# A change to a kernel

A Trainium2 kernel in Tile. Each change is traced through the code before it is run; then its result is given, and at the end why.

## The inputs

From the reference program:

~~~python
D_MODEL = 1024
BATCH = 1
SEQ = 1024
DEPTH = 2
D_MIX = 2 * D_MODEL
EPS = 1e-6
A_WIDTH = D_MIX // 2
A_HEAD_DIM = 64
A_Q_HEADS = A_WIDTH // A_HEAD_DIM
A_KV_HEADS = 4
A_GROUP = A_Q_HEADS // A_KV_HEADS
A_KV_WIDTH = A_KV_HEADS * A_HEAD_DIM
WINDOW = 128
A_BLOCK = 128
B_WIDTH = D_MIX // 4
B_HEADS = 4
B_DK = B_WIDTH // (2 * B_HEADS)
B_DV = B_WIDTH // B_HEADS
B_QK_WIDTH = B_HEADS * B_DK
B_GATE_RANK = 16
B_GATE_TAU = 16.0
B_CHUNK = 16
C_WIDTH = D_MIX // 4
C_GROUP_CH = 16
C_GROUPS = C_WIDTH // C_GROUP_CH
C_STATE = 64
PROJ_SIZES = (A_WIDTH, A_KV_WIDTH, A_KV_WIDTH, A_WIDTH,
              B_QK_WIDTH, B_QK_WIDTH, B_WIDTH, B_GATE_RANK, B_WIDTH,
              C_WIDTH, C_WIDTH)
PROJ_COLS = sum(PROJ_SIZES)
kernel_name = "hybrid_swa_gla_s5_parallel_heads"
_drawn_inputs = setup_inputs
def setup_inputs(seed: int = 0) -> dict:
    key = jax.random.key(seed)
    ks = jax.random.split(key, 24)
    L, D = DEPTH, D_MODEL
    nrm = lambda k, shape, s: jax.random.normal(k, shape, jnp.float32) * s
    n_idx = jnp.arange(C_STATE, dtype=jnp.float32)
    return {
        "x": nrm(ks[0], (BATCH, SEQ, D), 1.0),
        "c": nrm(ks[1], (BATCH, D), 1.0),
        "w_mod": nrm(ks[2], (L, D, 3 * D), D ** -0.5),
        "b_mod": nrm(ks[3], (L, 3 * D), 0.02),
        "g_pre": 1.0 + nrm(ks[4], (L, D), 0.02),
        "g_post": 1.0 + nrm(ks[5], (L, D), 0.02),
        "w_in": nrm(ks[6], (L, D, PROJ_COLS), D ** -0.5),
        "attn_sinks": nrm(ks[7], (L, A_Q_HEADS), 0.5),
        "gla_w_alpha": nrm(ks[8], (L, B_GATE_RANK, B_QK_WIDTH), B_GATE_RANK ** -0.5),
        "gla_b_alpha": nrm(ks[9], (L, B_QK_WIDTH), 0.1),
        "gla_norm_g": 1.0 + nrm(ks[10], (L, B_WIDTH), 0.02),
        "s5_a_re": -0.5 + nrm(ks[11], (L, C_GROUPS, C_STATE), 0.01),
        "s5_a_im": math.pi * n_idx + nrm(ks[12], (L, C_GROUPS, C_STATE), 0.01),
        "s5_log_dt": jax.random.uniform(ks[13], (L, C_GROUPS), jnp.float32, math.log(1e-3), math.log(1e-1)),
        "s5_b_re": nrm(ks[14], (L, C_GROUPS, C_STATE, C_GROUP_CH), (2 * C_GROUP_CH) ** -0.5),
        "s5_b_im": nrm(ks[15], (L, C_GROUPS, C_STATE, C_GROUP_CH), (2 * C_GROUP_CH) ** -0.5),
        "s5_c_re": nrm(ks[16], (L, C_GROUPS, C_GROUP_CH, C_STATE), (2 * C_STATE) ** -0.5),
        "s5_c_im": nrm(ks[17], (L, C_GROUPS, C_GROUP_CH, C_STATE), (2 * C_STATE) ** -0.5),
        "s5_d": nrm(ks[18], (L, C_WIDTH), 1.0),
        "s5_w_glu": nrm(ks[19], (L, C_WIDTH, C_WIDTH), C_WIDTH ** -0.5),
        "s5_b_glu": nrm(ks[20], (L, C_WIDTH), 0.02),
        "w_out": nrm(ks[21], (L, D_MIX, D), D_MIX ** -0.5),
    }
def setup_inputs(seed=0):
    import zlib
    import numpy as np
    out = dict(_drawn_inputs(seed))
    spreads = {}
    factors = {'g_post': 3.472,
     'gla_norm_g': 6.077,
     's5_a_re': 64.0,
     's5_log_dt': 30.672,
     's5_b_re': 31.8,
     's5_b_im': 31.048,
     's5_c_re': 30.648,
     's5_c_im': 29.6,
     's5_b_glu': 64.0,
     'attn_sinks': 6.368,
     's5_a_im': 8.0}
    for name, (base, spread) in spreads.items():
        noise = np.random.default_rng([zlib.crc32(name.encode()), seed]).standard_normal(out[name].shape)
        drawn = base * np.exp(spread * noise) if base else spread * noise
        out[name] = __import__('jax').numpy.asarray(drawn.astype(out[name].dtype))
    for name, factor in factors.items():
        out[name] = (out[name] * factor).astype(out[name].dtype)
    return out
~~~

## The kernel

This version passes the check below. Parts that the changes do not touch are left out, as marked.

~~~python
import math
from collections import deque
from contextlib import ExitStack
import numpy as np
import concourse.bass as bass
import concourse.tile as tile
from concourse import mybir
from concourse.masks import make_identity
from concourse._compat import with_exitstack
F32 = mybir.dt.float32
F32R = mybir.dt.float32r
BF16 = mybir.dt.bfloat16
U8 = mybir.dt.uint8
I32 = mybir.dt.int32
AF = mybir.ActivationFunctionType
ALU = mybir.AluOpType
AX = mybir.AxisListType
PSUM = bass.MemoryType.PSUM
DRAM = bass.MemoryType.DRAM
P = 128
D = 1024
S = 1024
DEPTH = 2
NT = S // P
KD = D // P
EPS = 1e-6
OFF_AQ, OFF_AK, OFF_AV, OFF_AG = 0, 1024, 1280, 1536
OFF_BQ, OFF_BK, OFF_BV, OFF_BLR, OFF_BG = 2560, 2816, 3072, 3584, 3600
OFF_CU, OFF_CG = 4112, 4624
MIX_A = (0, 1, 2, 3, 4, 5, 13, 15)
MIX_B = (8, 9, 10, 11)
MIX_C = (12, 6, 14, 7)
class Trunk:
    def __init__(self, ctx, tc, ins, out, dbg=None):
        self.ctx, self.tc, self.nc = ctx, tc, tc.nc
        self.i = ins
        self.out = out
        self.dbg = dbg or {}
    def split(self, hi, lo, src):
        self.nc.scalar.copy(hi, src)
        self.nc.vector.tensor_tensor(out=lo, in0=src, in1=hi.bitcast(F32), op=ALU.subtract)
    def setup(self):
        nc, tc, ctx = self.nc, self.tc, self.ctx
        self.cp = ctx.enter_context(tc.tile_pool(name="const", bufs=1))
        self.big = ctx.enter_context(tc.tile_pool(name="big", bufs=1))
        self.wp = ctx.enter_context(tc.tile_pool(name="wp", bufs=1))
        self.lp = ctx.enter_context(tc.tile_pool(name="lp", bufs=2))
        self.dp = ctx.enter_context(tc.tile_pool(name="dp", bufs=1, space=DRAM))
        self.ps = ctx.enter_context(tc.tile_pool(name="ps", bufs=8, space=PSUM))
        self.Hr = self.big.tile([P, 16, S], F32R, name="H")
        self.M = self.big.tile([P, 16, S], F32, name="M")
        self.ident = self.cp.tile([P, P], F32, name="ident")
        make_identity(nc, self.ident)
        self.ones = self.cp.tile([P, P], F32, name="ones")
        nc.vector.memset(self.ones, 1.0)
        self.nhalf = self.cp.tile([P, 16], F32, name="nhalf")
        nc.vector.memset(self.nhalf, -0.5)
        self.vraw = self.M[:, 14:16, :].rearrange("p a b -> p (a b)").rearrange("p (g t n) -> p g t n", g=4, t=NT)
        self.xmid = self.dp.tile([S, D], F32, name="xmid")
        self.ggd = [self.dp.tile([1, D], F32, name=f"gg{l}") for l in range(DEPTH)]
        self.ss = [self.cp.tile([P, 2, KD], F32, name=f"ss{l}") for l in range(DEPTH)]
        self.q, self.credit = deque(), 0.0
    def pool(self, name, bufs=2):
        return self.tc.tile_pool(name=name, bufs=bufs, reuse_waits="tile")
    def psum(self, name="ps"):
        tag, bufs = ("pj", 2) if name == "pj" else ("ps", 6)
        return self.ps.tile([P, 512], F32, tag=tag, name=name, bufs=bufs)
    def queue(self, name, gen, units=4):
        self.q.append([name, gen, units, units > 0])
    def prefetch(self, n=0):
        if len(self.q) > n and self.q[n][3]:
            next(self.q[n][1])
            self.q[n][3] = False
    def unit(self):
        while self.q:
            self.prefetch()
            if next(self.q[0][1], "end") != "end":
                self.q[0][2] -= 1
                if self.q[0][2] <= 2:
                    self.prefetch(1)
                return True
            self.q.popleft()
        return False
    def pump(self, n):
        self.credit += n
        while self.credit >= 1:
            if not self.unit():
                self.credit = 0.0
                return
            self.credit -= 1
    def finish(self, name=None):
        while self.q and (name is None or any(e[0] == name for e in self.q)):
            self.unit()
    def drive(self, main, rate=1.0):
        for n in main:
            self.pump(rate * (1 if n is None else n))
    def rstd(self, ss, n, w=1):
        nc = self.nc
        nc.gpsimd.tensor_scalar(out=ss, in0=ss, scalar1=1.0 / n, scalar2=EPS, op0=ALU.mult, op1=ALU.add)
        nc.gpsimd.tensor_tensor(out=ss, in0=ss, in1=self.nhalf[:, :w], op=ALU.pow)
    def mod_add(self, acc, w, k):
        if k == 0:
            self.nc.vector.tensor_scalar_mul(acc, w, self.cc[:, 0:1])
        else:
            self.nc.vector.scalar_tensor_tensor(out=acc, in0=w, scalar=self.cc[:, k:k + 1], in1=acc,
                                                op0=ALU.mult, op1=ALU.add)
    def mod_cols(self, l, j, accs):
        nc = self.nc
        bm = self.lp.tile([P, KD], F32, name="bm")
# ... lines 110 to 113 left out
        dst = self.ss[l][:, j, :]
        nc.vector.tensor_tensor(out=dst, in0=pm[:, 0:KD], in1=bm, op=ALU.add)
        if j:
            gp = self.lp.tile([P, KD], F32, name="gp")
            nc.sync.dma_start(gp, self.i["g_pre"][l].rearrange("(k p) -> p k", p=P))
            nc.vector.scalar_tensor_tensor(out=dst, in0=dst, scalar=1.0, in1=gp, op0=ALU.add, op1=ALU.mult)
    def mod_part(self, l, j):
# ... lines 121 to 128 left out
        if j < 4:
            bm = self.lp.tile([P, KD], F32, name="bm")
# ... lines 131 to 136 left out
            if j >= 2:
                gp = self.lp.tile([P, KD], F32, name="gp")
# ... lines 139 to 155 left out
    def startup(self):
        nc, i, M = self.nc, self.i, self.M
        self.cc = self.cp.tile([P, KD], F32, name="cc")
        nc.sync.dma_start(self.cc, i["c"].rearrange("o (k p) -> p (o k)", p=P))
        nc.scalar.activation(self.cc, self.cc, AF.Silu)
        def xtile(t):
            x = stage[t]
            ss = self.lp.tile([P, 1], F32, name="ss1", bufs=3)
# ... lines 164 to 177 left out
        def use(n):
            if n < NT:
                return xtile(n)
            k, j = n % KD, 2 - n // KD
            self.mod_add(acc[j], stage[n], k)
            if k == KD - 1:
                self.mod_cols(0, j, lambda k: acc[j][:, k * P:(k + 1) * P])
        acc = [M[:, 14, :], M[:, 15, :]]
        stage = [M[:, 8 + n, :] for n in range(6)]
        stage += [self.sp.tile([P, D], F32, name="stage", bufs=6) for _ in range(6)]
# ... lines 188 to 203 left out
        for sl in (slice(0, 256), slice(256, 512), slice(512, 1024)):
# ... lines 205 to 209 left out
    def prenorm(self, l, x_sb, xn, t):
        nc = self.nc
        shift, gs = self.ss[l][:, 0, :], self.ss[l][:, 1, :]
        junk = self.sp.tile([P, D], BF16, name="junk", tag="junk", bufs=1)
        ss = self.lp.tile([P, 1], F32, name="ss1", bufs=3)
        nc.scalar.activation(junk, x_sb, AF.Square, accum_out=ss)
# ... lines 216 to 218 left out
        v = self.sp.tile([P, KD, P], F32, name="hv", bufs=2)
# ... lines 220 to 234 left out
        sl = slice(t * P, (t + 1) * P)
        self.split(self.Hr[:, 0:KD, sl], self.Hr[:, KD:2 * KD, sl], v)
        yield
    def wraw(self):
        return self.wp.tile([P, 544], F32, name="wraw", tag="wraw", bufs=3)
    def wsplit(self, shape, srcs):
        nc = self.nc
        raw = self.wraw()
        hi = self.wp.tile([P, 544], F32R, name="whi", tag="whi", bufs=4)
        lo = self.wp.tile([P, 544], F32R, name="wlo", tag="wlo", bufs=4)
# ... lines 245 to 259 left out
        for half in range(2):
# ... lines 261 to 272 left out
    def proj_tok(self, l, cols, sink):
        nc = self.nc
        N = sum(n for _, n in cols)
# ... lines 276 to 289 left out
    def attn_consts(self):
        nc = self.nc
        dist = self.cp.tile([P, 2 * P], F32, name="dist")
        nc.gpsimd.iota(dist, pattern=[[-1, 2 * P]], base=P, channel_multiplier=1,
                       allow_small_or_imprecise_dtypes=True)
        nc.gpsimd.affine_select(out=dist, in_=dist, pattern=[[-1, 2 * P]], compare_op=ALU.is_ge,
                                fill=1e34, base=P, channel_multiplier=1)
        nc.gpsimd.affine_select(out=dist, in_=dist, pattern=[[1, 2 * P]], compare_op=ALU.is_ge,
                                fill=1e34, base=-1, channel_multiplier=-1)
        self.dist = dist
        self.slopes = np.exp2(-8.0 * np.arange(1, 17, dtype=np.float32) / np.float32(16)).astype(np.float32)
    def attn_layer(self, l):
        nc = self.nc
        self.sink = self.lp.tile([P, 16], F32, name="sink")
        nc.sync.dma_start(self.sink, self.i["attn_sinks"][l:l + 1, :].to_broadcast([P, 16]))
        nc.gpsimd.tensor_scalar(out=self.sink, in0=self.sink, scalar1=-1.0, scalar2=1.0, op0=ALU.mult, op1=ALU.mult)
        self.kd = self.ap.tile([P, 2, S], F32R, name="kd", bufs=1)
        self.vg = self.ap.tile([P, NT, P], F32R, name="vg", bufs=1)
    def proj_av(self, l):
        nc = self.nc
        self.lr = self.lp.tile([P, NT, 16], F32, name="lr", bufs=1)
        def sink(pj, t):
            nc.scalar.mul(self.vraw[:, :, t, :], pj[:, 0:256].rearrange("p (g n) -> p g n", g=4), 0.5)
            nc.vector.tensor_copy(self.lr[:, t, :], pj[:, 256:272])
        return self.proj_tok(l, [(OFF_AV, 256), (OFF_BLR, 16)], sink)
    def proj_ak(self, l, pair):
        return self.proj_T(l, OFF_AK + pair * P,
                           lambda pj, half, ts_: self.nc.scalar.copy(self.M[:, 12 + pair, ts_], pj))
    def keys(self, g, half):
        nc = self.nc
        sl = slice(half * 512, (half + 1) * 512)
        src = self.M[64 * (g % 2):64 * (g % 2) + 64, 12 + g // 2, sl]
        for e in range(2):
            ps_ = slice(64 * e, 64 * e + 64)
            nc.scalar.copy(self.kd[ps_, 0, sl], src)
            nc.vector.tensor_tensor(out=self.kd[ps_, 1, sl], in0=src, in1=self.kd[ps_, 0, sl].bitcast(F32),
                                    op=ALU.subtract)
    def values(self, g, half):
        ts_ = slice(half * 4, half * 4 + 4)
        self.split(self.vg[:, ts_, 0:64], self.vg[:, ts_, 64:128], self.vraw[:, g, ts_, :])
    def w2(self, name):
        return self.ap.tile([P, 512], F32, name=name, tag="w2", bufs=4)
    def proj_aq(self, l, pair):
        nc = self.nc
        qs = self.qs[pair] = [self.ap.tile([P, 2, 512], F32R, name="qs", bufs=3) for _ in range(2)]
        def sink(pj, half, ts_):
            q = qs[half]
            for h in range(2):
                src = pj[64 * h:64 * h + 64, :]
                nc.scalar.mul(q[0:64, h, :], src, 0.125)
                nc.vector.scalar_tensor_tensor(out=q[64:128, h, :], in0=src, scalar=0.125,
                                               in1=q[0:64, h, :].bitcast(F32),
                                               op0=ALU.mult, op1=ALU.subtract)
        return self.proj_T(l, OFF_AQ + pair * P, sink)
    def advance(self, flight, gen=None):
        if gen is not None:
            flight.append(gen)
        for f in list(flight):
            if next(f, "end") == "end":
                flight.remove(f)
    def attention(self, l, side):
# ... lines 351 to 363 left out
        def enqueue(name):
            if name == "glu":
                self.queue(name, self.s5_glu(l), 0)
            else:
                self.queue(name, make[name[0]](l, int(name[1:])))
        def step(gen):
            if next(gen, "end") != "end":
                flight.append(gen)
        for name in ("q0", "g0", "g1"):
            enqueue(name)
        for half in range(2):
            self.keys(0, half)
            self.values(0, half)
        for pair in range(8):
# ... lines 378 to 382 left out
            bias = self.ap.tile([P, 2, 2 * P], F32, name="bias")
# ... lines 384 to 420 left out
        for _ in side:
            pass
        self.finish()
    def attn_block(self, pair, b, qs, bias):
# ... lines 425 to 427 left out
        k0 = max(b - 1, 0) * P
        n = 2 * P if b else P
        o0 = 2 * P - n
        p = self.ap.tile([P, 2, 2 * P + 1], F32, name="p", bufs=3)
# ... lines 432 to 438 left out
        st = self.ap.tile([P, 4], F32, name="st", bufs=4)
# ... lines 440 to 449 left out
        dg = self.ap.tile([P, 2, P], F32, name="dg", bufs=2)
# ... lines 451 to 454 left out
        pt = self.psum("pT")
        for kt in range(nk):
# ... lines 457 to 459 left out
        ph = self.ap.tile([P, 512], F32R, name="ph", bufs=1)
        pl = self.ap.tile([P, 512], F32R, name="pl", bufs=1)
        self.split(ph[:, 0:nk * 256], pl[:, 0:nk * 256], pt[:, 0:nk * 256])
        yield
        po = self.psum("po")
        for kt in range(nk):
# ... lines 466 to 469 left out
        t2 = self.ap.tile([64, 256], F32, name="t2", bufs=1)
        nc.scalar.copy(t2, po[64:128, 0:256])
        m = self.M[:, MIX_A[pair], b * P:(b + 1) * P]
        o = self.ap.tile([P, P], F32, name="o") if pair < 6 else m
# ... lines 474 to 476 left out
        if pair < 6:
            nc.gpsimd.tensor_tensor(out=m, in0=m, in1=o, op=ALU.mult)
    def gla_consts(self):
        nc = self.nc
        self.lmask = []
        with self.pool("gm") as gp:
            for e in range(7):
                L = 1 << e
                nb = P // (2 * L)
                m = gp.tile([P, nb, L], F32, name="gm")
                nc.gpsimd.memset(m, 1.0)
                nc.gpsimd.affine_select(out=m, in_=m, pattern=[[-2 * L, nb], [0, L]], compare_op=ALU.is_ge,
                                        fill=0.0, base=0, channel_multiplier=1)
                nc.gpsimd.affine_select(out=m, in_=m, pattern=[[2 * L, nb], [0, L]], compare_op=ALU.is_ge,
                                        fill=0.0, base=L - 1, channel_multiplier=-1)
                mu = self.cp.tile([P, nb, L], U8, name=f"lmask{e}")
                nc.gpsimd.tensor_copy(mu, m)
                self.lmask.append(mu)
    def proj_bqk(self, l, j):
        nc = self.nc
        def sink(pj, half, ts_):
            if j < 2:
                nc.scalar.mul(self.M[:, j, ts_], pj, 0.125)
            else:
                nc.scalar.copy(self.M[:, j, ts_], pj)
        return self.proj_T(l, (OFF_BQ if j < 2 else OFF_BK) + (j % 2) * P, sink)
    def proj_bv(self, l, j):
        self.vb = self.M[:, 4:8, :].rearrange("p a b -> p (a b)").rearrange("p (t n) -> p t n", t=NT)
        return self.proj_tok(l, [(OFF_BV + j * 256, 256)], lambda pj, t: self.nc.scalar.copy(
            self.vb[:, t, j * 256:(j + 1) * 256], pj[:, :256]))
    def gla(self, l):
        nc = self.nc
        i = self.i
        wa = self.lp.tile([16, 256], F32, name="wa", bufs=1)
        nc.sync.dma_start(wa, i["gla_w_alpha"][l])
        ba = self.lp.tile([P, 2], F32, name="ba", bufs=1)
        nc.sync.dma_start(ba, i["gla_b_alpha"][l].rearrange("(j p) -> p j", p=P))
        gn = self.lp.tile([P, 4], F32, name="gn", bufs=1)
        nc.sync.dma_start(gn, i["gla_norm_g"][l].rearrange("(j p) -> p j", p=P))
        nc.gpsimd.tensor_scalar(out=gn, in0=gn, scalar1=0.5, scalar2=1.0, op0=ALU.mult, op1=ALU.mult)
        self.gst = {}
        lrT = self.x4("lrT")[0:16, :]
        for h in range(2):
            pl = self.psum("plr")
            for j in range(4):
                nc.tensor.transpose(pl[0:16, j * P:(j + 1) * P], self.lr[:, h * 4 + j, :], self.ident)
            nc.vector.tensor_copy(lrT[:, h * 512:(h + 1) * 512], pl[0:16, :])
        bc = []
        for pr in range(2):
            bc.append((yield from self.gla_decay(pr, wa, ba, lrT)))
        A = [self.gla_a(pr) for pr in range(2)]
        items = [self.gla_states(pr, bc[pr]) for pr in range(2)]
        items += [self.gla_level(pr, e, bc[pr], A[pr]) for e in range(6, -1, -1) for pr in range(2)]
        yield from self.gla_diag(0, A[0])
        yield from self.gla_diag(1, A[1])
        flight = deque()
        while items or flight:
            if items:
                f = items.pop(0)
                next(f)
                flight.append(f)
            if len(flight) > 1 or not items:
                f = flight.popleft()
                if next(f, "end") != "end":
                    flight.appendleft(f)
            yield
        self.finish()
        prev = None
        for pr in range(2):
            for q in range(4):
                f = self.gla_out(pr, q, A[pr], *self.gst[pr], gn)
                next(f)
                yield
                if prev is not None:
                    for _ in prev:
                        pass
                prev = f
            if pr == 0:
                self.queue("k0", self.proj_ak(l, 0))
        for _ in prev:
            pass
    def x4(self, name):
        return self.gp.tile([P, S], F32, tag="X", name=name, bufs=5)
    def gla_decay(self, pr, wa, ba, lrT):
        nc = self.nc
        bc = self.gp.tile([P, S], F32, name="bc", bufs=2)
        for h in range(2):
            ts_ = slice(h * 512, (h + 1) * 512)
            pz = self.psum("pz")
            nc.tensor.matmul(pz, wa[:, pr * P:(pr + 1) * P], lrT[:, ts_], start=True, stop=True)
            ze = self.x4("ze")
            z, e = ze[:, 0:512], ze[:, 512:1024]
            nc.scalar.activation(z, pz, AF.Identity, bias=ba[:, pr:pr + 1])
            nc.vector.scalar_tensor_tensor(out=e, in0=z, scalar=-1.0, in1=z, op0=ALU.mult, op1=ALU.min)
            nc.scalar.activation(e, e, AF.Exp)
            nc.scalar.activation(e, e, AF.Ln, bias=1.0)
            nc.vector.scalar_tensor_tensor(out=e, in0=z, scalar=0.0, in1=e, op0=ALU.min, op1=ALU.subtract)
            for c in range(4):
                cs = slice(h * 512 + c * P, h * 512 + (c + 1) * P)
                nc.vector.tensor_tensor_scan(out=bc[:, cs], data0=self.ones, data1=e[:, c * P:(c + 1) * P],
                                             initial=0.0, op0=ALU.mult, op1=ALU.add)
            yield
        return bc
    def gla_states(self, pr, bc):
        nc, gp = self.nc, self.gp
        qT, kT = self.M[:, pr, :], self.M[:, 2 + pr, :]
        bc3 = bc.rearrange("p (c t) -> p c t", t=P)
        kt = self.x4("kt")
        kt3 = kt.rearrange("p (c t) -> p c t", t=P)
        nc.gpsimd.tensor_tensor(out=kt3, in0=bc3[:, :, P - 1:P].to_broadcast([P, NT, P]), in1=bc3, op=ALU.subtract)
        nc.scalar.activation(kt, kt, AF.Exp, scale=1.0 / 16)
        nc.vector.tensor_tensor(out=kt, in0=kt, in1=kT, op=ALU.mult)
        dec = gp.tile([P, NT], F32, name="dec", bufs=2)
        nc.scalar.activation(dec, bc3[:, :, P - 1], AF.Exp, scale=1.0 / 16)
        yield
        ktok = self.x4("ktok").rearrange("p (c t) -> p c t", t=P)
        for h in range(2):
            pk = self.psum("pk")
            for j in range(4):
                c = h * 4 + j
                nc.tensor.transpose(pk[:, j * P:(j + 1) * P], kt[:, c * P:(c + 1) * P], self.ident)
            nc.scalar.copy(ktok[:, h * 4:h * 4 + 4, :], pk.rearrange("p (c t) -> p c t", t=P))
        yield
        st = gp.tile([P, NT, P], F32, name="st", bufs=2)
        for h in range(2):
            pu = self.psum("pu")
            for j in range(4):
                c = h * 4 + j
                if c == NT - 1:
                    continue
                for e in range(2):
                    nc.tensor.matmul(pu[64 * e:64 * e + 64, j * P:(j + 1) * P], ktok[:, c, 64 * e:64 * e + 64],
                                     self.vb[:, c, (2 * pr + e) * P:(2 * pr + e + 1) * P], start=True, stop=True)
            for j in range(4):
                c = h * 4 + j
                if c == NT - 1:
                    continue
                if c == 0:
                    nc.vector.tensor_copy(st[:, 1, :], pu[:, 0:P])
                else:
                    nc.vector.scalar_tensor_tensor(out=st[:, c + 1, :], in0=st[:, c, :], scalar=dec[:, c:c + 1],
                                                   in1=pu[:, j * P:(j + 1) * P], op0=ALU.mult, op1=ALU.add)
            yield
        self.gst[pr] = st, bc
    def gla_a(self, pr):
        if pr == 0:
            return self.M[:, 12:14, :].rearrange("p a b -> p (a b)").rearrange("p (a t) -> p a t", t=P)
        return self.gp.tile([P, 16, P], F32, name="A", bufs=1)
    def gla_diag(self, pr, A):
        nc = self.nc
        qT, kT = self.M[:, pr, :], self.M[:, 2 + pr, :]
        idb = self.ident.unsqueeze(1).to_broadcast([P, 4, P])
        for q in range(4):
            pa = self.psum("pa")
            for j in range(4):
                e, c = divmod(q * 4 + j, NT)
                cs = slice(c * P, (c + 1) * P)
                nc.tensor.matmul(pa[:, j * P:(j + 1) * P], kT[64 * e:64 * e + 64, cs], qT[64 * e:64 * e + 64, cs],
                                 start=True, stop=True)
            nc.vector.tensor_tensor(out=A[:, q * 4:q * 4 + 4, :], in0=pa.rearrange("p (a t) -> p a t", t=P),
                                    in1=idb, op=ALU.mult)
            if q % 2:
                yield
    def gla_level(self, pr, e_, bc, A):
        nc = self.nc
        qT, kT = self.M[:, pr, :], self.M[:, 2 + pr, :]
        L = 1 << e_
        nb = P // (2 * L)
        X = self.x4("X")
        v = lambda T: T.rearrange("p (b h t) -> p b h t", h=2, t=L)
        Xv, Bv, qv, kv = v(X), v(bc), v(qT), v(kT)
        ref = Bv[:, :, 0, L - 1:L].to_broadcast([P, S // (2 * L), L])
        nc.gpsimd.tensor_tensor(out=Xv[:, :, 0, :], in0=ref, in1=Bv[:, :, 0, :], op=ALU.subtract)
        nc.gpsimd.tensor_tensor(out=Xv[:, :, 1, :], in0=Bv[:, :, 1, :], in1=ref, op=ALU.subtract)
        nc.scalar.activation(X, X, AF.Exp, scale=1.0 / 16)
        nc.vector.tensor_tensor(out=Xv[:, :, 0, :], in0=Xv[:, :, 0, :], in1=kv[:, :, 0, :], op=ALU.mult)
        nc.vector.tensor_tensor(out=Xv[:, :, 1, :], in0=Xv[:, :, 1, :], in1=qv[:, :, 1, :], op=ALU.mult)
        if e_ == 0:
            nc.scalar.activation(bc, bc, AF.Exp, scale=1.0 / 16)
            nc.gpsimd.tensor_tensor(out=bc, in0=bc, in1=qT, op=ALU.mult)
        yield
        for e in range(2):
            pa = self.psum("pa")
            for c in range(NT):
                xs = X[64 * e:64 * e + 64, c * P:(c + 1) * P]
                nc.tensor.matmul(pa[:, c * 64:(c + 1) * 64], xs,
                                 xs.rearrange("p (b h t) -> p b h t", h=2, t=L)[:, :, 1, :], start=True, stop=True)
            dst = A[:, e * NT:(e + 1) * NT, :].rearrange("p a (b h t) -> p a b h t", h=2, t=L)
            nc.vector.copy_predicated(dst[:, :, :, 1, :], self.lmask[e_].unsqueeze(1).to_broadcast([P, NT, nb, L]),
                                      pa.rearrange("p (a b t) -> p a b t", a=NT, t=L))
    def gla_out(self, pr, q, A, st, qe, gn):
        nc, gp = self.nc, self.gp
        if True:
            po = self.psum("po")
            for j in range(4):
                a = q * 4 + j
                e, c = divmod(a, NT)
                hd = 2 * pr + e
                dst = po[:, j * P:(j + 1) * P]
                nc.tensor.matmul(dst, A[:, a, :], self.vb[:, c, hd * P:(hd + 1) * P], start=True, stop=(c == 0))
                if c:
                    nc.tensor.matmul(dst, qe[64 * e:64 * e + 64, c * P:(c + 1) * P], st[64 * e:64 * e + 64, c, :],
                                     start=False, stop=True)
            sq = gp.tile([P, P], BF16, name="sq", bufs=1)
            ss = gp.tile([P, 4], F32, name="gss", bufs=2)
            po3 = po.rearrange("p (a t) -> p a t", t=P)
            for j in range(4):
                nc.scalar.activation(sq, po3[:, j, :], AF.Square, accum_out=ss[:, j:j + 1])
            self.rstd(ss, P, 4)
            on = self.x4("on")[:, 0:512].rearrange("p (a t) -> p a t", t=P)
            nc.vector.tensor_tensor(out=on, in0=po3, in1=ss.unsqueeze(2).to_broadcast([P, 4, P]), op=ALU.mult)
            yield
            pt = self.psum("pt")
            for j in range(4):
                nc.tensor.transpose(pt[:, j * P:(j + 1) * P], on[:, j, :], self.ident)
            hd = 2 * pr + q // 2
            m = self.M[:, MIX_B[hd], (q % 2) * 512:(q % 2 + 1) * 512]
            nc.vector.scalar_tensor_tensor(out=m, in0=pt, scalar=gn[:, hd:hd + 1], in1=m,
                                           op0=ALU.mult, op1=ALU.mult)
    def small(self, name):
        return self.st.tile([P, 64], F32, name=name, bufs=1)
    def exp_exact(self, out, x):
        v = self.nc.vector
        t, k, r = self.small("xe_t"), self.small("xe_k"), self.small("xe_r")
        ki = self.st.tile([P, 64], I32, name="xe_i", bufs=1)
        kj = self.st.tile([P, 64], I32, name="xe_j", bufs=1)
# ... lines 703 to 719 left out
        v.tensor_copy(out, t)
    def sincos(self, sn, cs, x):
        v = self.nc.vector
        k, r, h2, a, b = (self.small("sc_" + c) for c in "krhab")
# ... lines 724 to 734 left out
        def poly(t, n0):
            cf = [(-1) ** j / math.factorial(n0 + 2 * j) for j in range(1, 8)]
            v.tensor_scalar(out=t, in0=h2, scalar1=cf[-1], scalar2=None, op0=ALU.mult)
            for c in cf[-2::-1]:
                v.scalar_tensor_tensor(out=t, in0=t, scalar=c, in1=h2, op0=ALU.add, op1=ALU.mult)
# ... lines 740 to 746 left out
    def renorm(self, c, s_):
        v = self.nc.vector
        a, b = self.small("rn_a"), self.small("rn_b")
        v.tensor_tensor(out=a, in0=c, in1=c, op=ALU.mult)
        v.tensor_tensor(out=b, in0=s_, in1=s_, op=ALU.mult)
        v.tensor_tensor(out=a, in0=a, in1=b, op=ALU.add)
        v.tensor_scalar(out=a, in0=a, scalar1=-0.5, scalar2=1.5, op0=ALU.mult, op1=ALU.add)
        v.tensor_tensor(out=c, in0=c, in1=a, op=ALU.mult)
        v.tensor_tensor(out=s_, in0=s_, in1=a, op=ALU.mult)
    def square(self, co, so, c, s_):
        v = self.nc.vector
        a, b = self.small("sq_a"), self.small("sq_b")
        v.tensor_tensor(out=a, in0=c, in1=c, op=ALU.mult)
        v.tensor_tensor(out=b, in0=s_, in1=s_, op=ALU.mult)
        v.scalar_tensor_tensor(out=so, in0=c, scalar=2.0, in1=s_, op0=ALU.mult, op1=ALU.mult)
        v.tensor_tensor(out=co, in0=a, in1=b, op=ALU.subtract)
    def s5_consts(self):
        self.tab = [self.dp.tile([16, P, 4, 256], F32, name=f"s5tab{l}") for l in range(DEPTH)]
        self.turn = [self.dp.tile([P, 2, 16, P], F32, name=f"s5turn{l}") for l in range(DEPTH)]
        self.tabT = [self.dp.tile([P, 32, P], F32, name=f"s5tabT{l}") for l in range(DEPTH)]
        self.kpad = [self.dp.tile([32, 16, 15, 16], F32, name=f"s5k{l}") for l in range(DEPTH)]
        self.ud = [self.dp.tile([8, P, P], F32, name=f"s5u{c}") for c in range(4)]
        self.yd = [self.dp.tile([8, P, P], F32, name=f"s5y{c}") for c in range(4)]
        self.pold = [self.dp.tile([P, 50, 32], F32, name=f"s5p{l}") for l in range(DEPTH)]
        self.rho = self.cp.tile([P, 64], F32, name="rho")
    def s5_load(self):
        nc, i = self.nc, self.i
        self.ain = self.st.tile([64, 2, 64], F32, name="ain", bufs=1)
        nc.sync.dma_start(self.ain[:, 0, :], i["s5_a_re"].rearrange("l g p -> (l g) p"))
        nc.sync.dma_start(self.ain[:, 1, :], i["s5_a_im"].rearrange("l g p -> (l g) p"))
        self.dt = self.small("dt")
        for l in range(DEPTH):
            nc.sync.dma_start(self.dt[:, 32 * l:32 * l + 32], i["s5_log_dt"][l:l + 1, :].to_broadcast([P, 32]))
    def s5_poles(self):
        nc = self.nc
        v, g_ = nc.vector, nc.gpsimd
        st, ain, dt = self.st, self.ain, self.dt
        pa = self.psum("pa5")
# ... lines 785 to 798 left out
        W = st.tile([P, 50, 64], F32, name="W", bufs=1)
# ... lines 800 to 845 left out
    def s5_tables(self, l):
        nc = self.nc
        v, g_ = nc.vector, nc.gpsimd
        st, i = self.st, self.i
        pw = st.tile([P, 50, 32], F32, name="pw", bufs=1)
# ... lines 851 to 853 left out
        bx = [st.tile([P, 32, 16], F32, name=f"bx{j}", tag="t2", bufs=5) for j in range(2)]
# ... lines 855 to 860 left out
        bf = [st.tile([P, 32, 16], F32, name=f"bf{j}", tag="t2", bufs=5) for j in range(2)]
        tw = st.tile([P, 32, 16], F32, name="tw", tag="t2", bufs=5)
        bc = lambda t: t.unsqueeze(2).to_broadcast([P, 32, 16])
# ... lines 864 to 870 left out
        cin = st.tile([P, 4, P], F32, name="cin", bufs=1)
        nc.sync.dma_start(cin[:, :, 0:64], i["s5_c_re"][l].rearrange("(a g) c p -> (g c) a p", a=4))
        nc.sync.dma_start(cin[:, :, 64:128], i["s5_c_im"][l].rearrange("(a g) c p -> (g c) a p", a=4))
        cx = [st.tile([P, 32, 16], F32, name=f"cx{j}", tag="t2", bufs=5) for j in range(2)]
# ... lines 875 to 885 left out
        def out_tab(q, slot, t, eng):
            eng.dma_start(tabv[:, q * 4:(q + 1) * 4, slot, :], t.rearrange("p (b g) n -> p b (g n)", b=4))
        def powmul(dst, x, y, gs, pr_, pi_, k0):
            shp = [P, 8, 8, 16]
            pwr = pr_[:, k0:k0 + 8, gs].rearrange("p s g -> p g s").unsqueeze(3).to_broadcast(shp)
            pwi = pi_[:, k0:k0 + 8, gs].rearrange("p s g -> p g s").unsqueeze(3).to_broadcast(shp)
            d4 = dst.rearrange("p g (s c) -> p g s c", c=16)
            t2 = st.tile([P, 8, 8, 16], F32, name="pm_t", bufs=1)
            v.tensor_tensor(out=d4, in0=pwr, in1=x[:, gs, :].unsqueeze(2).to_broadcast(shp), op=ALU.mult)
            v.tensor_tensor(out=t2, in0=pwi, in1=y[:, gs, :].unsqueeze(2).to_broadcast(shp), op=ALU.mult)
            v.tensor_tensor(out=d4, in0=d4, in1=t2, op=ALU.add)
        def blocks(q):
            gs = slice(q * 8, q * 8 + 8)
            E = st.tile([P, 8, P], F32, name="E", bufs=2)
            powmul(E, bf[0], bf[1], gs, qr_, qi_, 0)
            yield
            O = st.tile([P, 8, P], F32, name="O", tag="t4", bufs=2)
            O2 = st.tile([P, 8, P], F32, name="O2", tag="t4", bufs=2)
# ... lines 904 to 909 left out
            G = st.tile([P, 8, P], F32, name="G", tag="t4", bufs=2)
            G2 = st.tile([P, 8, P], F32, name="G2", tag="t4", bufs=2)
# ... lines 912 to 926 left out
        tcs = st.tile([P, 2, 7, 16], F32, name="tcs", bufs=1)
# ... lines 928 to 930 left out
        def turns(q):
            gs = slice(q * 4, q * 4 + 4)
            cs = st.tile([P, 4, P], F32, name="cs", bufs=1)
            sn = st.tile([P, 4, P], F32, name="sn", bufs=1)
            t3 = st.tile([P, 2, 4, 64], F32, name="rt", bufs=1)
# ... lines 936 to 967 left out
        R = st.tile([P, 32, 16], F32, name="R", bufs=1)
        v.tensor_copy(R, pk.rearrange("p (g c) -> p g c", c=16))
        dc = st.tile([P, 32], F32, name="dc", bufs=1)
        v.memset(dc, 0.0)
        nc.sync.dma_start(dc[112:128], i["s5_d"][l].rearrange("(g c) -> c g", c=16))
        dd = st.tile([P, 32, 16], F32, name="dd", tag="t2", bufs=5)
# ... lines 974 to 976 left out
        zt = st.tile([16, 112], F32, name="zt", bufs=1)
# ... lines 978 to 984 left out
    def proj_cu(self, l, ct):
        nc = self.nc
        ut = self.gp.tile([P, S], F32, name="ut", bufs=1).rearrange("p (t n) -> p t n", t=8)
        def sink(pj, half, ts_):
            nc.scalar.copy(ut.rearrange("p t n -> p n t")[:, half * 64:half * 64 + 64, :],
                           pj.rearrange("p (n t) -> p n t", t=8))
        yield from self.proj_T(l, OFF_CU + ct * P, sink)
        nc.scalar.dma_start(self.ud[ct].rearrange("t p n -> p t n"), ut)
    def s5_step(self, l, n, flight):
        for room in range(2):
            if n >= room and (n - room) % 3 == 0:
                bb = (n - room) // 3 * 2 + room
                if bb < 16:
                    flight.append(self.s5_scan(l, bb, room))
        for f in list(flight):
            if next(f, "end") == "end":
                flight.remove(f)
    def s5_scan(self, l, bb, room):
# ... lines 1003 to 1008 left out
        U = room[:, 1792:2048].rearrange("p (g n) -> p g n", g=2)
# ... lines 1010 to 1034 left out
        py = self.psum("py")
# ... lines 1036 to 1043 left out
    def y_load(self, l, ct):
        self.nc.sync.dma_start(self.M[:, MIX_C[ct], :].rearrange("p (t n) -> p t n", t=8),
                               self.yd[ct].rearrange("t p n -> p t n"))
    def s5_glu(self, l):
        nc = self.nc
        v, i = nc.vector, self.i
        bg = self.lp.tile([P, 4], F32, name="bglu", bufs=1)
# ... lines 1051 to 1056 left out
        for half in range(2):
# ... lines 1058 to 1072 left out
    def gate(self, l, c0, slot):
        nc = self.nc
        def sink(pj, half, ts_):
            m = self.M[:, slot, ts_]
            nc.scalar.activation(m, pj, AF.Tanh, scale=0.5)
            nc.vector.scalar_tensor_tensor(out=m, in0=m, scalar=1.0, in1=pj, op0=ALU.add, op1=ALU.mult)
        return self.proj_T(l, c0, sink)
    def gate_b(self, l, j):
        return self.gate(l, OFF_BG + j * P, MIX_B[j])
    def gate_a(self, l, pair):
        if pair < 6:
            return self.gate(l, OFF_AG + pair * P, MIX_A[pair])
        return self.gate_late(l, OFF_AG + pair * P,
                              lambda half: (self.M[:, MIX_A[pair], half * 512:(half + 1) * 512], lambda t: t), 1.0)
    def gate_c(self, l, ct):
        return self.gate_late(l, OFF_CG + ct * P, lambda half: (
            self.M[:, MIX_C[ct], :].rearrange("p (t n) -> p n t", t=8)[:, half * 64:half * 64 + 64, :],
            lambda t: t.rearrange("p (n t) -> p n t", t=8)), 0.25)
    def gate_late(self, l, c0, part, f):
        nc = self.nc
        def sink(pj, half, ts_):
            t = self.w2("sgate")
            nc.scalar.activation(t, pj, AF.Tanh, scale=0.5)
            nc.vector.scalar_tensor_tensor(out=t, in0=t, scalar=1.0, in1=pj, op0=ALU.add, op1=ALU.mult)
            m, view = part(half)
            nc.vector.scalar_tensor_tensor(out=m, in0=view(t), scalar=f, in1=m, op0=ALU.mult, op1=ALU.mult)
        return self.proj_T(l, c0, sink)
    def mix_split(self, slot, t0, t1):
        n = (t1 - t0) * P
        hi = self.sp.tile([P, n], F32R, name="mhi", tag="mhi", bufs=3)
        lo = self.sp.tile([P, n], F32R, name="mlo", tag="mlo", bufs=3)
        if slot not in MIX_C:
            self.split(hi, lo, self.M[:, slot, t0 * P:t1 * P])
        else:
            self.split(hi.rearrange("p (n t) -> p n t", t=8), lo.rearrange("p (n t) -> p n t", t=8),
                       self.M[:, slot, :].rearrange("p (t n) -> p n t", t=8)[:, t0 * 16:t1 * 16, :])
        return hi, lo
    def out_proj(self, l):
# ... lines 1111 to 1114 left out
        gg = self.sp.tile([P, D], F32, name="gg", bufs=1)
# ... lines 1116 to 1142 left out
    def residual(self, l, gg, t, y0, y1):
        nc, sp = self.nc, self.sp
        ss = sp.tile([P, 2], F32, name="yss", bufs=3)
        rs = sp.tile([P, 1], F32, name="yrs", bufs=3)
        junk = sp.tile([P, D], BF16, name="junk", tag="junk", bufs=1)
        yn = sp.tile([P, D], F32, name="yn", bufs=3)
# ... lines 1149 to 1153 left out
        x_sb = sp.tile([P, D], F32, name="x_sb", bufs=2)
# ... lines 1155 to 1159 left out
        dst = self.out[0] if l == DEPTH - 1 else self.xmid
# ... lines 1161 to 1181 left out
        for _ in tail:
# ... lines 1183 to 1219 left out
def trunk_kernel(ctx, tc, ins, out):
    Trunk(ctx, tc, ins, out).run()
_INS = ["x", "c", "w_mod", "b_mod", "g_pre", "g_post", "w_in", "attn_sinks", "gla_w_alpha", "gla_b_alpha",
        "gla_norm_g", "s5_a_re", "s5_a_im", "s5_log_dt", "s5_b_re", "s5_b_im", "s5_c_re", "s5_c_im",
        "s5_d", "s5_w_glu", "s5_b_glu", "w_out"]
_OUTS = [((1, 1024, 1024), "float32")]
def kernel(**inputs):
# ... lines 1227 to 1233 left out
    for name in _INS:
        a = _np.ascontiguousarray(inputs[name])
        arrays[f"in_{name}_dram"] = a
        args[name] = nc.dram_tensor(f"in_{name}_dram", a.shape, _mybir.dt.from_np(a.dtype), kind="ExternalInput").ap()
    outs = []
    for i, (shape, dtype) in enumerate(_OUTS):
        dt = _mybir.dt.from_np(_np.dtype(dtype))
        outs.append(nc.dram_tensor(f"out_{i}_dram", shape, dt, kind="ExternalOutput").ap())
# ... lines 1242 to 1246 left out
~~~

## The check

Each version is built for the chip and then run in the instruction-level simulator with its race detector on. The run must end, and the outputs must be finite and agree with the reference within bounds. A version can fail by a data race, a semaphore race, a deadlock, NaN or inf, wrong values, a read of memory that it has not written, or a refusal by the build. The simulator fills memory that was never written with NaN and refuses most reads of bytes that still belong to an earlier tile. Tile gives a tile its slot at its first write; tiles of one tag take their slots in the order in which the code first writes them, while other ready work may be reordered; a deadlock over slots is found when the kernel is built. The race detector takes semaphore waits and drains, with what follows from them, as order. Queue order serves between TensorE's matmuls and transposes, except in the row-tile case below; on another engine it does not order a compute instruction's write after an earlier compute instruction's read, whatever the distance. It also counts as data races, when nothing orders them, two engines on one PSUM bank and 32-partition quadrant, reads included; two matmuls from different row tiles of one tiling mode into one bank and quadrant; and two Pool instructions in which different Q7 cores both read or both write the same 16 partitions, the cores being counted from each operand's start partition. A wait on an engine's compute instruction covers its earlier compute instructions. Most reads of SBUF or PSUM bytes last written under another tensor's name are refused, padding included.

## Change 1, to the kernel above

~~~diff
--- before.py
+++ after.py
@@ -479,6 +479,10 @@
     def gla_consts(self):
         nc = self.nc
         self.lmask = []
+        self.heads = self.cp.tile([P, 2], F32, name="heads")
+        nc.vector.memset(self.heads, 0.0)
+        for e in range(2):
+            nc.vector.memset(self.heads[64 * e:64 * e + 64, e:e + 1], 1.0)
         with self.pool("gm") as gp:
             for e in range(7):
                 L = 1 << e
@@ -525,10 +529,14 @@
         for pr in range(2):
             bc.append((yield from self.gla_decay(pr, wa, ba, lrT)))
         A = [self.gla_a(pr) for pr in range(2)]
-        items = [self.gla_states(pr, bc[pr]) for pr in range(2)]
+        self.xq = [self.gp.tile([P, 2, 512], F32, name=f"xq{j}", bufs=1) for j in range(2)]
+        for x in self.xq:
+            for e in range(2):
+                nc.gpsimd.memset(x[64 * e:64 * e + 64, 1 - e, :], 0.0)
+        self.nxq = 0
+        items = [self.gla_states(pr, bc[pr], A[pr]) for pr in range(2)]
+        items += [self.gla_diag(pr, A[pr]) for pr in range(2)]
         items += [self.gla_level(pr, e, bc[pr], A[pr]) for e in range(6, -1, -1) for pr in range(2)]
-        yield from self.gla_diag(0, A[0])
-        yield from self.gla_diag(1, A[1])
         flight = deque()
         while items or flight:
             if items:
@@ -544,7 +552,9 @@
         prev = None
         for pr in range(2):
             for q in range(4):
-                f = self.gla_out(pr, q, A[pr], *self.gst[pr], gn)
+                if q % 2 == 0:
+                    qe = self.gla_query(pr, q // 2, bc[pr])
+                f = self.gla_out(pr, q, A[pr], self.gst[pr], qe, gn)
                 next(f)
                 yield
                 if prev is not None:
@@ -556,7 +566,7 @@
         for _ in prev:
             pass
     def x4(self, name):
-        return self.gp.tile([P, S], F32, tag="X", name=name, bufs=5)
+        return self.gp.tile([P, S], F32, tag="X", name=name, bufs=4)
     def gla_decay(self, pr, wa, ba, lrT):
         nc = self.nc
         bc = self.gp.tile([P, S], F32, name="bc", bufs=2)
@@ -577,11 +587,11 @@
                                              initial=0.0, op0=ALU.mult, op1=ALU.add)
             yield
         return bc
-    def gla_states(self, pr, bc):
+    def gla_states(self, pr, bc, A):
         nc, gp = self.nc, self.gp
         qT, kT = self.M[:, pr, :], self.M[:, 2 + pr, :]
         bc3 = bc.rearrange("p (c t) -> p c t", t=P)
-        kt = self.x4("kt")
+        kt, ktok = A[:, 0:8, :].rearrange("p a t -> p (a t)"), A[:, 8:16, :]
         kt3 = kt.rearrange("p (c t) -> p c t", t=P)
         nc.gpsimd.tensor_tensor(out=kt3, in0=bc3[:, :, P - 1:P].to_broadcast([P, NT, P]), in1=bc3, op=ALU.subtract)
         nc.scalar.activation(kt, kt, AF.Exp, scale=1.0 / 16)
@@ -589,7 +599,6 @@
         dec = gp.tile([P, NT], F32, name="dec", bufs=2)
         nc.scalar.activation(dec, bc3[:, :, P - 1], AF.Exp, scale=1.0 / 16)
         yield
-        ktok = self.x4("ktok").rearrange("p (c t) -> p c t", t=P)
         for h in range(2):
             pk = self.psum("pk")
             for j in range(4):
@@ -597,7 +606,7 @@
                 nc.tensor.transpose(pk[:, j * P:(j + 1) * P], kt[:, c * P:(c + 1) * P], self.ident)
             nc.scalar.copy(ktok[:, h * 4:h * 4 + 4, :], pk.rearrange("p (c t) -> p c t", t=P))
         yield
-        st = gp.tile([P, NT, P], F32, name="st", bufs=2)
+        st = gp.tile([P, NT - 1, P], F32, name="st", bufs=2)
         for h in range(2):
             pu = self.psum("pu")
             for j in range(4):
@@ -612,31 +621,36 @@
                 if c == NT - 1:
                     continue
                 if c == 0:
-                    nc.vector.tensor_copy(st[:, 1, :], pu[:, 0:P])
+                    nc.vector.tensor_copy(st[:, 0, :], pu[:, 0:P])
                 else:
-                    nc.vector.scalar_tensor_tensor(out=st[:, c + 1, :], in0=st[:, c, :], scalar=dec[:, c:c + 1],
+                    nc.vector.scalar_tensor_tensor(out=st[:, c, :], in0=st[:, c - 1, :], scalar=dec[:, c:c + 1],
                                                    in1=pu[:, j * P:(j + 1) * P], op0=ALU.mult, op1=ALU.add)
             yield
-        self.gst[pr] = st, bc
+        self.gst[pr] = st
+    def next_xq(self):
+        self.nxq += 1
+        return self.xq[self.nxq % 2]
+    def gla_query(self, pr, half, bc):
+        xq = self.next_xq()
+        sl = slice(half * 512, half * 512 + 512)
+        for e in range(2):
+            h = slice(64 * e, 64 * e + 64)
+            self.nc.vector.tensor_tensor(out=xq[h, e, :], in0=bc[h, sl], in1=self.M[h, pr, sl], op=ALU.mult)
+        return xq
     def gla_a(self, pr):
         if pr == 0:
             return self.M[:, 12:14, :].rearrange("p a b -> p (a b)").rearrange("p (a t) -> p a t", t=P)
         return self.gp.tile([P, 16, P], F32, name="A", bufs=1)
     def gla_diag(self, pr, A):
         nc = self.nc
-        qT, kT = self.M[:, pr, :], self.M[:, 2 + pr, :]
-        idb = self.ident.unsqueeze(1).to_broadcast([P, 4, P])
-        for q in range(4):
-            pa = self.psum("pa")
-            for j in range(4):
-                e, c = divmod(q * 4 + j, NT)
-                cs = slice(c * P, (c + 1) * P)
-                nc.tensor.matmul(pa[:, j * P:(j + 1) * P], kT[64 * e:64 * e + 64, cs], qT[64 * e:64 * e + 64, cs],
-                                 start=True, stop=True)
-            nc.vector.tensor_tensor(out=A[:, q * 4:q * 4 + 4, :], in0=pa.rearrange("p (a t) -> p a t", t=P),
-                                    in1=idb, op=ALU.mult)
-            if q % 2:
-                yield
+        qk = self.x4("qk")
+        nc.vector.tensor_tensor(out=qk, in0=self.M[:, pr, :], in1=self.M[:, 2 + pr, :], op=ALU.mult)
+        yield
+        pd = self.psum("pd")
+        for c in range(NT):
+            nc.tensor.matmul(pd[:, 2 * c:2 * c + 2], qk[:, c * P:(c + 1) * P], self.heads, start=True, stop=True)
+        nc.vector.tensor_tensor(out=A, in0=self.ident.unsqueeze(1).to_broadcast([P, 16, P]),
+                                in1=pd[:, 0:16].unsqueeze(2).to_broadcast([P, 16, P]), op=ALU.mult)
     def gla_level(self, pr, e_, bc, A):
         nc = self.nc
         qT, kT = self.M[:, pr, :], self.M[:, 2 + pr, :]
@@ -650,48 +664,51 @@
         nc.gpsimd.tensor_tensor(out=Xv[:, :, 1, :], in0=Bv[:, :, 1, :], in1=ref, op=ALU.subtract)
         nc.scalar.activation(X, X, AF.Exp, scale=1.0 / 16)
         nc.vector.tensor_tensor(out=Xv[:, :, 0, :], in0=Xv[:, :, 0, :], in1=kv[:, :, 0, :], op=ALU.mult)
-        nc.vector.tensor_tensor(out=Xv[:, :, 1, :], in0=Xv[:, :, 1, :], in1=qv[:, :, 1, :], op=ALU.mult)
+        xq = self.next_xq()
+        for e in range(2):
+            h = slice(64 * e, 64 * e + 64)
+            nc.vector.tensor_tensor(out=xq[h, e, :].rearrange("p (b t) -> p b t", t=L), in0=Xv[h, :, 1, :],
+                                    in1=qv[h, :, 1, :], op=ALU.mult)
         if e_ == 0:
             nc.scalar.activation(bc, bc, AF.Exp, scale=1.0 / 16)
-            nc.gpsimd.tensor_tensor(out=bc, in0=bc, in1=qT, op=ALU.mult)
-        yield
-        for e in range(2):
+        yield
+        for h in range(2):
             pa = self.psum("pa")
-            for c in range(NT):
-                xs = X[64 * e:64 * e + 64, c * P:(c + 1) * P]
-                nc.tensor.matmul(pa[:, c * 64:(c + 1) * 64], xs,
-                                 xs.rearrange("p (b h t) -> p b h t", h=2, t=L)[:, :, 1, :], start=True, stop=True)
-            dst = A[:, e * NT:(e + 1) * NT, :].rearrange("p a (b h t) -> p a b h t", h=2, t=L)
+            for j in range(4):
+                c = h * 4 + j
+                nc.tensor.matmul(pa[:, j * P:(j + 1) * P], X[:, c * P:(c + 1) * P], xq[:, :, c * 64:(c + 1) * 64],
+                                 start=True, stop=True)
+            dst = A[:, h * NT:(h + 1) * NT, :].rearrange("p a (b h t) -> p a b h t", h=2, t=L)
             nc.vector.copy_predicated(dst[:, :, :, 1, :], self.lmask[e_].unsqueeze(1).to_broadcast([P, NT, nb, L]),
                                       pa.rearrange("p (a b t) -> p a b t", a=NT, t=L))
     def gla_out(self, pr, q, A, st, qe, gn):
         nc, gp = self.nc, self.gp
-        if True:
-            po = self.psum("po")
-            for j in range(4):
-                a = q * 4 + j
-                e, c = divmod(a, NT)
-                hd = 2 * pr + e
-                dst = po[:, j * P:(j + 1) * P]
-                nc.tensor.matmul(dst, A[:, a, :], self.vb[:, c, hd * P:(hd + 1) * P], start=True, stop=(c == 0))
-                if c:
-                    nc.tensor.matmul(dst, qe[64 * e:64 * e + 64, c * P:(c + 1) * P], st[64 * e:64 * e + 64, c, :],
-                                     start=False, stop=True)
-            sq = gp.tile([P, P], BF16, name="sq", bufs=1)
-            ss = gp.tile([P, 4], F32, name="gss", bufs=2)
-            po3 = po.rearrange("p (a t) -> p a t", t=P)
-            for j in range(4):
-                nc.scalar.activation(sq, po3[:, j, :], AF.Square, accum_out=ss[:, j:j + 1])
-            self.rstd(ss, P, 4)
-            on = self.x4("on")[:, 0:512].rearrange("p (a t) -> p a t", t=P)
-            nc.vector.tensor_tensor(out=on, in0=po3, in1=ss.unsqueeze(2).to_broadcast([P, 4, P]), op=ALU.mult)
-            yield
-            pt = self.psum("pt")
-            for j in range(4):
-                nc.tensor.transpose(pt[:, j * P:(j + 1) * P], on[:, j, :], self.ident)
-            hd = 2 * pr + q // 2
-            m = self.M[:, MIX_B[hd], (q % 2) * 512:(q % 2 + 1) * 512]
-            nc.vector.scalar_tensor_tensor(out=m, in0=pt, scalar=gn[:, hd:hd + 1], in1=m,
+        po = self.psum("po")
+        for j in range(4):
+            a = q * 4 + j
+            c, e = divmod(a, 2)
+            hd = 2 * pr + e
+            dst = po[:, j * P:(j + 1) * P]
+            nc.tensor.matmul(dst, A[:, a, :], self.vb[:, c, hd * P:(hd + 1) * P], start=True, stop=(c == 0))
+            if c:
+                nc.tensor.matmul(dst, qe[:, e, c % 4 * P:(c % 4 + 1) * P], st[:, c - 1, :], start=False, stop=True)
+        sq = gp.tile([P, P], BF16, name="sq", bufs=1)
+        ss = gp.tile([P, 4], F32, name="gss", bufs=2)
+        po3 = po.rearrange("p (a t) -> p a t", t=P)
+        for j in range(4):
+            nc.scalar.activation(sq, po3[:, j, :], AF.Square, accum_out=ss[:, j:j + 1])
+        self.rstd(ss, P, 4)
+        on = self.x4("on")[:, 0:512].rearrange("p (a t) -> p a t", t=P)
+        nc.vector.tensor_tensor(out=on, in0=po3, in1=ss.unsqueeze(2).to_broadcast([P, 4, P]), op=ALU.mult)
+        yield
+        pt = self.psum("pt")
+        for j in range(4):
+            nc.tensor.transpose(pt[:, j * P:(j + 1) * P], on[:, j, :], self.ident)
+        pt3 = pt.rearrange("p (c e t) -> p c e t", e=2, t=P)
+        for e in range(2):
+            hd = 2 * pr + e
+            m = self.M[:, MIX_B[hd], q * 256:(q + 1) * 256].rearrange("p (c t) -> p c t", t=P)
+            nc.vector.scalar_tensor_tensor(out=m, in0=pt3[:, :, e, :], scalar=gn[:, hd:hd + 1], in1=m,
                                            op0=ALU.mult, op1=ALU.mult)
     def small(self, name):
         return self.st.tile([P, 64], F32, name=name, bufs=1)
~~~

### Trace

1. The diff, hunk by hunk.
 - `gla_consts`: new `heads` [P, 2] in `cp`, zeroed, then ones in two half-columns.
 - `gla`: two `xq` tiles [P, 2, 512] (`bufs=1`, names `xq0`, `xq1`), half zeroed on Pool; counter `nxq`; `gla_states` receives `A`; both `gla_diag` generators move from `yield from` into `items`, ahead of the 14 levels.
 - `gla` tail: `gla_query` builds `qe` for every two `q`.
 - `x4`: tag "X" goes from 5 slots to 4.
 - `gla_states`: `kt` and `ktok` become views of `A`; `st` has 7 slices, shifted by one.
 - `next_xq`, `gla_query` are new; `gla_diag` is rewritten through `qk` (tag X) and `pd` (tag ps).
 - `gla_level`: the query half goes to `xq`; each matmul covers a chunk for both heads.
 - `gla_out`: index order `a = 2c + e`; full-height `qe`/`st` matmul.

2. `heads`: `memset(self.heads, 0.0)` covers all bytes, then rows 64e..64e+63 of column e become 1. In `gla_diag`, `pd[:, 2c:2c+2] = qk[:, c].T @ heads` gives, per token, the sum of q·k over each half, at columns 2c and 2c+1. The product with `ident` broadcast over 16 puts that on the diagonal of `A[:, 2c+e, :]`. It has one PSUM tensor input and one SBUF input, writing SBUF: legal on VectorE. Columns 0..15 of `pd` are the ones read and all are written. This closes.

3. Layout of `A`. For level half h, `pa[:, j*P:(j+1)*P]` receives 2 × 64 columns, ordered (e, b t). With NT = 8 groups of 64, group 2j+e is chunk c = 4h+j, head e, and `dst` starts at 8h, so it is `A[:, 2c+e]`. In `gla_out`, `c, e = divmod(a, 2)` agrees; `pt3` as (c e t) with two chunks per q and `q * 256` for `m` agrees too. The layouts are consistent.

4. Zero padding. `xq[64e:64e+64, 1-e]` is zeroed once, and `gla_level` and `gla_query` write only `xq[h, e]`. Thus a full 128-row contraction gives each head its own half. `st` rows of head 0 and head 1 are likewise selected by `qe[:, e]`. The slice shift checks out: c = 0 writes `st[:, 0]`, c = 6 writes `st[:, 6]` from `st[:, 5]`, and `gla_out` reads `st[:, c-1]`. Closed.

5. `kt`/`ktok` in `A`. States of `pr` use `A[pr]` as scratch, and `gla_diag` of the same `pr` overwrites it in its second part. Is that emitted after the last `ktok` read? The driver always advances the oldest flight entry until it ends, so d0's second part follows both s0 and s1. Order is right.

6. Driver by hand. Each trip starts one item with `next(f)`, then `popleft`s one entry, advances it, and puts it back with `appendleft` unless it ended. `gla_states` has four yields: one from its start and three more, so the fourth advance ends it.
 - Trip 1: s0 starts. Trip 2: s1 starts, s0 does `ktok`. Trip 3: d0 starts (`qk0`), s0 advances. Trip 4: d1 starts (`qk1`), s0 advances. Trip 5: level (6,0) starts, s0 ends.
 - Trips 6 to 9: levels (6,1), (5,0), (5,1), (4,0) start; s1 advances and ends at trip 9.
 - Trip 10: (4,1) starts, d0 ends. Trip 11: (3,0) starts, d1 ends. Trip 12: (3,1) starts, and only now the second part of (6,0), its matmuls, is emitted.
 Eight levels have therefore run their first parts before any level's matmuls.

7. Which `xq` does each level take? `next_xq` gives indices 1, 0, 1, 0, 1, 0, 1, 0 for (6,0), (6,1), (5,0), (5,1), (4,0), (4,1), (3,0), (3,1). The matmul of (6,0) closes over its local `xq`, which is `xq[1]`. Before that matmul stands in the code, (5,0), (4,0) and (3,0) have each written `xq[1]` again: the lines are `nc.vector.tensor_tensor(out=xq[h, e, :]..., in0=Xv[h, :, 1, :], ...)`. These tiles are allocated once, so there is no slot rotation to separate generations. By traced dependencies the matmul of (6,0) must follow the write from (3,0), and would multiply the keys of (6,0) with the queries of (3,0). If the kernel ran, its values would be wrong.

8. Does it get that far? Tag X has 4 slots. First writes in code order: `qk0`, `qk1`, X60, X61, X50, X51, X40, X41, X30, X31. The four slots go to `qk0`, `qk1`, X60, X61. X50 waits for the release of `qk0`, whose last reader is d0's matmul group at trip 10. That group needs `qk0`, `heads` and a PSUM slot following the `pk`/`pu` tiles of s1, none of which depends on an X tile. It may be scheduled earlier, so X50 gets its slot; X51 likewise takes that of `qk1`.

9. Next is X40, with the four slots held by X60, X61, X50, X51.
 - X60 is released only after the matmuls of (6,0). Those read `xq[1]` as written by (3,0).
 - The write by (3,0) reads X30, which is first written after X40 within the tag.
 - X61 is released after the matmuls of (6,1) at trip 13, which read `xq[0]` as written by (3,1), hence X31, also after X40.
 - X50 and X51 have their matmuls at trips 14 and 15, after still later writers of the same `xq` tiles.
 So X40 needs one of these releases, and every release needs an X tile first written after X40. Can other ready work break this? Reordering cannot move X30 ahead of X40 within the tag, nor the matmul ahead of the write it depends on. The cycle is closed.

10. Why did the earlier form with 5 slots not close such a cycle? There the matmul read `X` for both operands, so its operands tied the reader of an old X to no newer X; with the 5 slots of that kernel the old X drained. The new dependence is through the shared `xq`, not merely the smaller slot count.

11. Remaining places. `gla_query` reads `bc` after the `e_ == 0` exponential, and `self.finish()` follows the flight loop; the order holds. Vector operands for `xq[h]` all start at partition 0 or 64 together, so no mixed quadrant arises. Space: 8 KiB for `xq`, minus 4 KiB for X and 1 KiB for `st`, is about 3 KiB growth per partition; the pool total cannot be formed from the printed lines. Row tiles: level matmuls now use all 128 rows, which removes row-tile pairs.

12. Weighing. Two faults stem from the driver's lead of eight levels over two `xq` tiles: stale queries (wrong values) and the slot cycle of step 9. The cycle is present on every schedule and is met first, when the kernel is built. A space refusal remains a small unprovable possibility. The forecast is a deadlock over the X slots.

Verdict before the run: it deadlocks (chance of passing: 3 in 100).

### Result

The version deadlocked.

~~~text
DeadlockException: Deadlock detected!
Tile bm_6688 (needed by I-6689, InstDMACopy from kernel.py::131) is waiting for a slot of tag 'bm' (without tag= or offset=, a tile's tag is its name) of pool 'lp' (bufs=2); all of that tag's slots are held by bm_5579, bm_6182.
Tile gn_11268 (needed by I-11269, InstDMACopy from kernel.py::519) is waiting for a slot of tag 'gn' (without tag= or offset=, a tile's tag is its name) of pool 'lp' (bufs=1); all of that tag's slots are held by gn_2191.
Tile bglu_15081 (needed by I-15082, InstDMACopy from kernel.py::1068) is waiting for a slot of tag 'bglu' (without tag= or offset=, a tile's tag is its name) of pool 'lp' (bufs=1); all of that tag's slots are held by bglu_6130.
Tile X_2588 (needed by I-2589, InstTensorTensor from kernel.py::663) is waiting for a slot of tag 'X' (without tag= or offset=, a tile's tag is its name) of pool 'gla' (bufs=4); all of that tag's slots are held by X_2459, X_2479, X_2524, X_2558.
Tile pj_3477 (needed by I-3478, InstMatmult from kernel.py::266) is waiting for a slot of tag 'pj' (without tag= or offset=, a tile's tag is its name) of pool 'ps' (bufs=2); all of that tag's slots are held by pj_3296, pj_3376.
Tile whi_3575 (needed by I-3578, InstTensorCopy from kernel.py::40) is waiting for a slot of tag 'whi' (without tag= or offset=, a tile's tag is its name) of pool 'wp' (bufs=4); all of that tag's slots are held by whi_3466, whi_3472, whi_3507, whi_3513.
Tile wraw_3674 (needed by I-3677, InstDMACopy from kernel.py::251) is waiting for a slot of tag 'wraw' (without tag= or offset=, a tile's tag is its name) of pool 'wp' (bufs=3); all of that tag's slots are held by wraw_3574, wraw_3580, wraw_3657.
If the tiles on a line above must be live at the same time, raise bufs= for their tag or give some of them another tag.
  line 1259, in kernel: with _tile.TileContext(nc) as tc:
~~~

## Trying a fix

Step 9 found this: X_2588 is the (4,0) tile; X_2459, X_2479, X_2524 and X_2558 are (6,0) through (5,1), all with `bufs=4`. The driver must keep at most two generators in flight. Separately, the Pool `xq` zeroing should start at partition 0.

~~~diff
--- before.py
+++ after.py
@@ -532,6 +532,5 @@
         self.xq = [self.gp.tile([P, 2, 512], F32, name=f"xq{j}", bufs=1) for j in range(2)]
         for x in self.xq:
-            for e in range(2):
-                nc.gpsimd.memset(x[64 * e:64 * e + 64, 1 - e, :], 0.0)
+            nc.gpsimd.memset(x, 0.0)
         self.nxq = 0
         items = [self.gla_states(pr, bc[pr], A[pr]) for pr in range(2)]
@@ -540,5 +539,5 @@
         flight = deque()
         while items or flight:
-            if items:
+            if items and len(flight) < 2:
                 f = items.pop(0)
                 next(f)
~~~

Each level's matmuls now precede the next write of its `xq` tile, and in code order only two levels are in flight. The loop still takes 25 trips, so the side queue keeps its pace. The whole-tile memset avoids Pool cores 0 to 3 writing partitions 64 to 127, which full-height Pool writes give to cores 4 to 7. About 3 KiB more per partition and races hidden by the deadlock remain as risks. Chance of passing: 84 in 100.

The patched version passed the check.

The run confirms that at most two generators in flight end the slot wait; on a chip the patched version was not run. By the code this cures both the cycle and the stale queries, since each level's matmuls precede the next write of its `xq` tile. It gives up starting levels while states are unfinished, and keeps the rest of the change, apart from zeroing the `xq` tiles whole. The whole-tile Pool memset was not tested alone, so its need is unproven.

## Why change 1 failed

The rule combines three things: Tile's slot wait, first writes kept in code order within a tag, and the traced dependency of a reader on the latest write before it in the code. A reader emitted after a newer generation's write to a fixed tile also waits for what that write needs, here a newer slot of tag X.

The earlier kernel let levels run ahead as well, but its matmul took both operands from its own `X`, and with its 5 slots the old tiles drained.

On a chip. The build stops while the instructions are being ordered, so no program exists and nothing reaches a chip.

The trace in hindsight. Steps 6, 7 and 9 decided it, and they hold: the second half of (6,0) falls on trip 12, two shared `xq` tiles tie its matmul to (3,0), and the cycle closes at X40. The message confirms an X slot wait with four holders; which levels they are remains an inference from the code. The stale queries of step 7 were never run, because the build stopped first. The space doubt of step 11 is settled for the patched version, which keeps the same tiles and passed.

To carry over. When a generator pipeline moves an operand from a rotating tile into a few fixed tiles, count how many first halves the driver emits before the oldest second half, with slower generators at the head of the queue, and compare that with the number of fixed tiles.
